# A change to a kernel

A Trainium2 kernel in raw Bass. Each change is traced through the code before it is run; then its result is given, and at the end why.

## The inputs

From the reference program:

~~~python
D_MODEL = 1024
BATCH = 1
SEQ = 256
DEPTH = 2
CONV_WIDTH = 512
CONV_K = 3
SSM_WIDTH = 512
SSM_GROUP = 16
SSM_GROUPS = SSM_WIDTH // SSM_GROUP
SSM_STATE = 64
DT_MIN = 0.001
DT_MAX = 0.1
ATTN_HEADS = 8
HEAD_DIM = 64
ATTN_WIDTH = ATTN_HEADS * HEAD_DIM
IDX_HEADS = 4
IDX_DIM = 64
TOPK_MAX = 256
Q_BLOCK = 128
ROPE_THETA = 10000.0
N_BRANCH = 3
D_FF_DENSE = 2816
N_EXPERTS = 8
TOP_K_EXPERTS = 2
D_FF_EXPERT = 3584
N_DENSE_LAYERS = (DEPTH + 1) // 2
N_MOE_LAYERS = DEPTH // 2
EPS = 1e-6
IN_SIZES = (CONV_WIDTH, CONV_WIDTH, CONV_WIDTH, SSM_WIDTH, ATTN_WIDTH, HEAD_DIM, HEAD_DIM,
            IDX_HEADS * IDX_DIM, IDX_DIM, IDX_HEADS, N_BRANCH * D_MODEL)
IN_COLS = sum(IN_SIZES)
kernel_name = "hybrid_conv_s5_dsa_moe_block"
~~~

The reference program's inputs, by name, type and shape:

~~~text
x: float32 [1, 256, 1024]
ln1_g: float32 [2, 1024]
w_in: float32 [2, 1024, 6084]
conv_w: float32 [2, 3, 512]
ssm_lam_re: float32 [2, 32, 64]
ssm_lam_im: float32 [2, 32, 64]
ssm_log_dt: float32 [2, 32]
ssm_b_re: float32 [2, 32, 64, 16]
ssm_b_im: float32 [2, 32, 64, 16]
ssm_c_re: float32 [2, 32, 16, 64]
ssm_c_im: float32 [2, 32, 16, 64]
ssm_d: float32 [2, 512]
ssm_w_glu: float32 [2, 512, 512]
q_norm_g: float32 [2, 64]
k_norm_g: float32 [2, 64]
w_out_a: float32 [2, 512, 1024]
w_out_b: float32 [2, 512, 1024]
w_out_c: float32 [2, 512, 1024]
w_o: float32 [2, 1024, 1024]
ln2_g: float32 [2, 1024]
ffn_w1: float32 [1, 1024, 2816]
ffn_w3: float32 [1, 1024, 2816]
ffn_w2: float32 [1, 2816, 1024]
router_w: float32 [1, 1024, 8]
moe_w1: float32 [1, 8, 1024, 3584]
moe_w3: float32 [1, 8, 1024, 3584]
moe_w2: float32 [1, 8, 3584, 1024]
~~~

## The kernel

This version passes the check below. Parts that the changes do not touch are left out, as marked.

~~~python
from contextlib import ExitStack
import numpy as np
import concourse.bass as bass
from concourse import mybir
ALU = mybir.AluOpType
ACT = mybir.ActivationFunctionType
F32 = mybir.dt.float32
F32R = mybir.dt.float32r
I32 = mybir.dt.int32
AX_X = mybir.AxisListType.X
P = 128
D = 1024
SEQ = 256
BLOCKS = SEQ // P
DEPTH = 2
KD = D // P
# ... lines 17 to 19 left out
GROUP = 16
STATE = 64
SCHUNKS = (SSM // GROUP) * STATE // P
# ... lines 23 to 27 left out
EXPERTS = 8
FF_EXPERT = 3584
EPS = 1e-6
SLOTS = 96
ROUNDS = -(-SEQ // SLOTS)
TILE = 32
TILES = SLOTS // TILE
NEG = -1e30
# ... lines 36 to 41 stand in the diff
RAW = 6
SPLIT = 3
# ... lines 44 to 53 stand in the diff
C_KV, C_Q, C_SU, C_AU, C_AC, C_AB, C_GA, C_OA, C_GC, C_OC, C_GB, C_GB2, C_GLU, C_GB3, C_OB, C_WO = (
    0, 2, 4, 6, 8, 10, 12, 16, 18, 22, 24, 26, 27, 28, 29, 31)
# ... lines 56 to 73 left out
def mixer_stream(w_in, w_out_a, w_out_b, w_out_c, w_glu, w_o, layer):
    wi = w_in[layer].rearrange("(k p) n -> p k n", p=P)
    stripe = lambda col, width: [(wi[:, 4 * h:4 * h + 4, col:col + width], (4, width)) for h in range(2)]
    rows = lambda w: [(w.rearrange("(k p) n -> p k n", p=P)[:, 2 * h:2 * h + 2, :], (2, D))
# ... lines 78 to 89 left out
    def step(self, ins):
        ins.then_inc(self.sem, 1)
        self.n += 1
    def join(self):
        self.eng.wait_ge(self.sem, self.n)
    def then(self, ins):
        self.step(ins)
        self.join()
def trunk(nc, x, gains, w_in, par, w_glu, w_out_a, w_out_b, w_out_c, w_o, rope, slot_ids, ffn_w1, ffn_w3, ffn_w2,
          router_w, moe_w1, moe_w3, moe_w2, table_store, out):
    with ExitStack() as ctx:
        def sb(name, shape, dt=F32, scope=ctx):
            return scope.enter_context(nc.sbuf_tensor(name, shape, dt))
        def sem(name):
            return ctx.enter_context(nc.semaphore(name))
        ps = ctx.enter_context(nc.psum_tensor("ps", [P, 8, HALF], F32))
        raw = sb("raw", [P, RAW, CHUNK])
# ... lines 107 to 115 left out
        ident = sb("ident", [P, P])
        ones = sb("ones", [P, P])
# ... lines 118 to 157 left out
        row_ofs = (row_of, keybias[0:SCHUNKS, :, :].rearrange("p b k -> p (b k)"))
# ... lines 159 to 168 stand in the diff
        with ExitStack() as dense_end:
            hid2_hi = sb("hid2_hi", [P, HALF], F32R, dense_end)
            sb("dense_gap", [P, 3 * HALF], F32, dense_end)
# ... lines 172 to 178 stand in the diff
        y_lo = sb("y_lo", [P, D], F32R, ffn)[0:SLOTS]
        router_sb = sb("router_sb", [P, KD, EXPERTS], F32, ffn)
        sel_r = sb("sel_r", [P, BLOCKS, EXPERTS], F32R, ffn)
        channel_gain = sb("channel_gain", [P, KD], F32, ffn)
        upper_r = sb("upper_r", [P, P], F32R, ffn)
        ones_r = sb("ones_r", [P, P], F32R, ffn)
        slot_id = sb("slot_id", [P, 2, P], F32, ffn)
        pick = sb("pick", [P, BLOCKS, P], F32, ffn)[:, :, 0:SLOTS]
        pickT = sb("pickT", [P, BLOCKS, P], F32R, ffn)[0:SLOTS]
# ... lines 188 to 193 left out
        most = sb("most", [P, 1], F32, ffn)
        most_i = sb("most_i", [1, 1], I32, ffn)
        token_of = sb("token_of", [P, 1], I32, ffn)
        token_id = sb("token_id", [P, BLOCKS], F32, ffn)
# ... lines 198 to 204 left out
        last_hidT = xgT_all[:, KD:2 * KD, :].rearrange("p k n -> p (k n)")[:, 0:WIDE]
        raw_full = [sem(f"raw_full{i}") for i in range(RAW)]
        hi_done, lo_done, used = sem("hi_done"), sem("lo_done"), sem("used")
# ... lines 208 to 226 left out
        S = {n: sem(n) for n in names}
# ... lines 228 to 232 left out
        def acc_before(rnd, e):
            return 1 + 2 * BLOCKS if rnd == 0 else ACC_FIRST + 4 * (EXPERTS * (rnd - 1) + e)
        def scattered_before(rnd, e):
# ... lines 236 to 241 stand in the diff
            k, w = shape
            return buf[:, n % (RAW if buf is raw else SPLIT), 0:k * w].rearrange("p (k n) -> p k n", k=k)
        def split_hi(act, n, turns=0, width=CHUNK):
            act.wait_ge(raw_full[n % RAW], 16 * (n // RAW + 1) + 16 * turns)
            if n >= NATIVE + SPLIT - 1:
                act.wait_ge(used, n - SPLIT + 1 + 6 * turns)
            act.activation(w_hi[:, n % SPLIT, 0:width], raw[:, n % RAW, 0:width], ACT.Copy)\
               .then_inc(hi_done, NATIVE + 1 if n == NATIVE else 1)
        def split_lo(dve, n, seen=None, width=CHUNK):
            dve.wait_ge(hi_done, n + 1 if seen is None else seen)
# ... lines 252 to 254 left out
        def value(eng, v):
            return v if isinstance(v, int) else eng.snap(v)
# ... lines 257 to 356 left out
        def s5_powers(eng, own, first=0, last=7):
# ... lines 358 to 371 left out
            for level in range(first, last):
# ... lines 373 to 390 left out
                last = eng.tensor_tensor(dst[:, 1, n:2 * n, :], by_re[:, 1], by_im[:, 0], ALU.add)
# ... lines 392 to 442 left out
        def state_at(q):
# ... lines 444 to 448 left out
            else:
                at = size * (q if q in (2, 3) else q - 4)
# ... lines 451 to 456 left out
        def flat(t):
            return t.rearrange("p a b -> p (a b)")
# ... lines 459 to 470 left out
        def _(sp):
            for b in range(BLOCKS):
                sp.dma_start(x_tok[:, b, :], x[0][b * P:(b + 1) * P, :]).then_inc(S[f"x_loaded{b}"], 16)
            def load(n, src, dst):
                if n >= RAW:
                    sp.wait_ge(used if n - RAW < NATIVE else lo_done, n - RAW + 1)
# ... lines 477 to 485 left out
            def load_at(n, turns, src, read=lo_done):
                free = value(sp, n - RAW + 1 + 6 * turns)
                sp.wait_ge(read, free)
                shape = tuple(src.shape[1:])
                sp.dma_start(slot_view(raw, n, shape), src).then_inc(raw_full[n % RAW], 16)
            def dense():
# ... lines 492 to 494 left out
                with sp.Fori(0, (DENSE_STRIPES - 1) // 2) as t:
                    for h in range(2):
                        m = n + 2 + 3 * h
                        col = sp.snap((2 * t + 1 + h) * DENSE_W)
                        row = sp.snap((2 * t + h) * 2)
# ... lines 500 to 503 left out
                load(last, w2d[:, 2 * (DENSE_STRIPES - 1):2 * DENSE_STRIPES, :], slot_view(raw, last, (2, D)))
            w1e = moe_w1[0].rearrange("e (k p) n -> p (e k) n", p=P)
            w3e = moe_w3[0].rearrange("e (k p) n -> p (e k) n", p=P)
            w2e = moe_w2[0].rearrange("e (k p) n -> p (e k) n", p=P)
            K2 = FF_EXPERT // P
# ... lines 509 to 535 stand in the diff
                    expert(e, False)
                expert(EXPERTS - 1, True)
            mixer(0)
# ... lines 539 to 543 left out
            with sp.If(most_tokens > SLOTS):
                for rnd in range(1, ROUNDS):
                    experts(rnd)
                sp.wait_ge(S["acc_done"], acc_before(ROUNDS, 0))
            for i in range(4):
                half, b = i // 2, i % 2
                cols = slice(half * HALF, (half + 1) * HALF)
                sp.wait_ge(S["acc_done"], acc_before(0, EXPERTS - 1) + i + 1)
# ... lines 552 to 555 left out
        def _(pe):
# ... lines 557 to 561 left out
            def whole_columns(n, bank, k0, width, first, last, blocks=range(BLOCKS)):
# ... lines 563 to 568 left out
                if BLOCKS - 1 in blocks:
                    mm.then_inc(used, 1)
            def whole_channels(n, bank, k0, first, last):
# ... lines 572 to 578 left out
                mm.then_inc(used, 1)
            def columns(n, bank, k0, nk, width, first, last, seen=None):
                pe.wait_ge(lo_done, n + 1 if seen is None else seen)
# ... lines 582 to 587 left out
                mm.then_inc(used, 1)
            def channels(n, bank, k0, x_hi, x_lo, first, last):
# ... lines 590 to 600 left out
                mm.then_inc(used, 1)
# ... lines 602 to 836 left out
                def stripe(c, bank, half, width=HALF):
                    if c0 + c + half < NATIVE:
                        whole_columns(c0 + c + half, bank, 4 * half, width, half == 0, half == 1)
                        return
                    columns(c0 + c + half, bank, 4 * half, 4, width, half == 0, half == 1)
# ... lines 842 to 1014 left out
            def dense():
                n0 = DENSE0
                def up(n, i, turns, parts=(0, 1)):
                    for which in parts:
                        bank, read = ((0, S["sil_done"]), (1, S["hid_done"]))[which]
                        if i is not None:
                            pe.wait_ge(read, i)
                        pe.wait_ge(lo_done, n + which + 1 + 6 * turns)
                        hi, lo = (slot_view(w, n + which, (KD, DENSE_W)) for w in (w_hi, w_lo))
                        for k in range(KD):
                            for c in range(DENSE_W // P):
                                dst = ps[:, bank, c * SEQ:(c + 1) * SEQ]
                                cols = slice(c * P, (c + 1) * P)
                                pe.matmul(dst, hi[:, k, cols], hT_hi[:, k, :], start=k == 0 and c == 0, stop=False,
                                          skip_group_check=True)
                                pe.matmul(dst, lo[:, k, cols], hT_hi[:, k, :], start=False, stop=False,
                                          skip_group_check=True)
                                mm = pe.matmul(dst, hi[:, k, cols], hT_lo[:, k, :], start=False, stop=k == KD - 1,
                                               skip_group_check=True)
                        mm.then_inc(used, 1)
# ... lines 1035 to 1037 left out
                def first_up():
# ... lines 1039 to 1041 left out
                    pe.wait_ge(lo_done, n0 + 1)
# ... lines 1043 to 1055 left out
                    mm.then_inc(used, 1)
# ... lines 1057 to 1062 left out
                pairs = (DENSE_STRIPES - 1) // 2
                def stripe(t, h, spread=False):
                    m = n0 + 2 + 3 * h
                    i = 2 * t + 1 + h
                    up(m, i, t)
                    if spread:
                        spread_a(1)
                    pe.wait_ge(S["hidT_lo_done"], i)
                    rows(m + 2, 0, x_hi, x_lo, False, False, bank=4, seen=m + 3 + 6 * t)
# ... lines 1072 to 1077 left out
                pe.wait_ge(S["hidT_lo_done"], DENSE_STRIPES - 1)
                two_rows(n0 + DENSE_CHUNKS - 2, ((x_hi, x_lo, 0), (last_hi, last_lo, 0)), 4, S["x_parts"],
                         DENSE_STRIPES)
            def route():
                def logits_of(b):
                    dst = ps[:, 0, b * EXPERTS:(b + 1) * EXPERTS]
                    for k in range(KD):
# ... lines 1085 to 1087 left out
                        mm = pe.matmul(dst, y_back[:, b, 0, tok], router_sb[:, k, :], start=b == 0 and k == 0,
                                       stop=k == KD - 1, skip_group_check=True)
# ... lines 1090 to 1092 left out
                        pe.matmul(ps[:, 3, :], hT_hi[:, 0, 0:P], hT_hi[:, 0:2, :].rearrange("p k t -> p (k t)"),
                                  start=True, stop=True, skip_group_check=True)
# ... lines 1095 to 1112 stand in the diff
                n0 = MOE0 + rnd * EXPERTS * MOE_CHUNKS
                e0 = rnd * EXPERTS
                i0 = DENSE_STRIPES + e0 * MOE_STRIPES
                def loaded(m, turns):
                    pe.wait_ge(raw_full[m % RAW], 16 * (m // RAW + 1) + 16 * turns)
                def four_tiles(bank, x_of, w, first, last, wide=WIDE):
                    rest = HALF - wide
                    for g in range(TILES):
                        pe.matmul(ps[tile_rows(g), bank, 0:wide], x_of(g), w[:, 0:wide], start=first, stop=last,
                                  skip_group_check=True, tile_position=(0, TILE * g))
                    for g in range(TILES):
                        mm = pe.matmul(ps[SLOTS:P, bank, g * rest:(g + 1) * rest], x_of(g), w[:, wide:HALF],
                                       start=first and g == 0, stop=last, skip_group_check=True,
                                       tile_position=(0, SLOTS))
                    return mm
# ... lines 1128 to 1163 stand in the diff
                        for chunk in range(2):
                            m = n + chunk
# ... lines 1166 to 1172 stand in the diff
                                mm.then_inc(used, 1)
                        if half == 0:
                            mm.then_inc(S["y_half"], 1)
                def gather(e):
                    pe.wait_ge(S["pick_done"], BLOCKS * (e0 + e + 1))
                    if rnd == 0:
                        pe.wait_ge(S["h_rows_made"], BLOCKS)
                    for k in range(KD):
                        for b in range(BLOCKS):
                            mm = pe.matmul(ps[:, 6 + k // 4, (k % 4) * P:(k % 4) * P + SLOTS],
                                           h_all[:, b, k * P:k * P + P], pick[:, b, :],
                                           start=k % 4 == 0 and b == 0, stop=b == 1, skip_group_check=True)
                        if k % 4 == 3:
                            mm.then_inc(S["gather_ps"], 1)
                def find_tokens(e):
# ... lines 1188 to 1194 stand in the diff
                    pe.wait_ge(S["xg_loaded"], 16 * (e0 + e))
                    for k in range(KD):
                        tr = pe.transpose(ps[:, 6 + k // 4, (k % 4) * P:(k % 4) * P + SLOTS],
                                          xg_tok[:, k * P:k * P + P], ident[0:SLOTS, 0:SLOTS])
                        if k % 4 == 3:
# ... lines 1200 to 1206 stand in the diff
                    pe.wait_ge(S["pickT_done"], scattered + 1)
# ... lines 1208 to 1214 stand in the diff
                                           stop=True, skip_group_check=True)
# ... lines 1216 to 1265 stand in the diff
                gather(0)
# ... lines 1267 to 1274 stand in the diff
                else:
                    with pe.Fori(0, EXPERTS - 1) as e:
# ... lines 1277 to 1292 left out
        def _(act):
# ... lines 1294 to 1316 left out
            def turned_hi(i, b, ready, bank, done, halves=(0, 1)):
                for half in halves:
                    act.wait_ge(ready, 4 * i + 2 * b + half + 1)
                    act.activation(turned_of(hT_hi, b, half), turned_ps(bank, b, half), ACT.Copy).then_inc(done, 1)
# ... lines 1321 to 1325 left out
            def sigmoid_gate(layer, c, k, half):
                act.wait_ge(used, MIX0[layer] + c + 2)
# ... lines 1328 to 1582 left out
            def silu(i, after, width=HALF):
                act.wait_ge(used, after)
                act.wait_ge(S["hid_done"], i)
                act.activation(sil[:, 0:width], ps[:, 0, 0:width], ACT.Silu).then_inc(S["sil_done"], 1)
            def dense():
                n = DENSE0
                def made_hi(i, rows_used):
                    act.wait_ge(S["hid_done"], i + 1)
                    if rows_used is not None:
                        act.wait_ge(used, rows_used)
                    act.activation(hidT_hi[:, :], hid[:, :], ACT.Copy).then_inc(S["hidT_hi_done"], 1)
# ... lines 1594 to 1626 left out
                act.wait_ge(S["hid_done"], i + 2)
                act.activation(hid2_hi[:, :], hid[:, :], ACT.Copy).then_inc(S["hidT_hi_done"], 1)
            def route():
                act.wait_ge(S["upper_made"], 1)
                act.activation(upper_r[:, :], upper[:, :], ACT.Copy).then_inc(S["triangle_done"], 1)
# ... lines 1632 to 1644 left out
            def choice_exp():
                act.wait_ge(S["top_r"], 1)
                act.activation(flat(rt[:, 2]), flat(rt[:, 1]), ACT.Exp).then_inc(S["exp_r"], 1)
            def experts(rnd):
                n0 = MOE0 + rnd * EXPERTS * MOE_CHUNKS
                e0 = rnd * EXPERTS
                i0 = DENSE_STRIPES + e0 * MOE_STRIPES
                def xg(e):
# ... lines 1653 to 1695 stand in the diff
                            y(e, 0)
                            y(e, 1)
                        return
                    if rnd == 0:
# ... lines 1700 to 1711 stand in the diff
            mixer(0)
# ... lines 1713 to 1722 left out
        def _(dve):
            own = Chain(dve, dve_step)
            def add(i, b, half, bank, after=None):
                if (b, half) == (1, 1):
                    dve.wait_ge(used, after)
# ... lines 1728 to 1800 left out
            def add_skip(layer, c):
                dve.wait_ge(S["y_ps"], 2 * layer + c // 2 + 1)
                at = (c % 2) * SEQ
# ... lines 1804 to 2058 left out
            def times_up(sil_seen, w3_used, turned, width=HALF, lows=None):
                dve.wait_ge(S["sil_done"], sil_seen)
                dve.wait_ge(used, w3_used)
                if turned is not None:
                    dve.wait_ge(S["hidT_ps"], turned)
                if lows is not None:
                    dve.wait_ge(S["hidT_lo_done"], lows)
                dve.tensor_tensor(hid[:, 0:width], sil[:, 0:width], ps[:, 1, 0:width], ALU.mult)\
                   .then_inc(S["hid_done"], 1)
            def dense():
# ... lines 2069 to 2084 left out
                with dve.Fori(0, (DENSE_STRIPES - 3) // 2) as t:
                    hi_at = [dve.snap(n + 7 + k + 1 + 6 * t) for k in range(6)]
                    w3_at = [dve.snap(n + 4 + 3 * h + 6 * t) for h in range(2)]
# ... lines 2088 to 2105 left out
                dve.tensor_tensor(hid2_lo[:, :], hid[:, :], hid2_hi[:, :].bitcast(F32), ALU.subtract)\
                   .then_inc(S["hidT_lo_done"], 1)
            def route():
# ... lines 2109 to 2125 left out
                lg, shifted_l, ex, gt, eq, rank, keep, _, tmp = (rt[:, k] for k in range(9))
# ... lines 2127 to 2133 left out
                first, second = (rt8[:, :, k:k + 1].broadcast_to([P, BLOCKS, EXPERTS]) for k in range(2))
# ... lines 2135 to 2138 left out
                dve.tensor_reduce(rts[:, 0, :], gt, AX_X, ALU.add).then_inc(S["top_r"], 1)
# ... lines 2140 to 2144 left out
                for b in range(BLOCKS):
                    own.step(dve.scalar_tensor_tensor(keep[:, b, :], rank[:, b, :], rts[:, 1, b:b + 1], eq[:, b, :],
                                                      ALU.is_le, ALU.mult))
                own.join()
                dve.tensor_tensor(flat(sel_r[:, :, :]), flat(keep), flat(gt), ALU.add).then_inc(S["picked"], 1)
                dve.wait_ge(S["picked"], 1)
# ... lines 2151 to 2157 stand in the diff
                ex, tmp = rt[:, 2], rt[:, 8]
                dve.wait_ge(S["exp_r"], 1)
                own.then(dve.tensor_tensor(flat(tmp), flat(ex), flat(sel_r[:, :, :]).bitcast(F32), ALU.mult))
                own.then(dve.tensor_reduce(rts[:, 2, :], tmp, AX_X, ALU.add))
# ... lines 2162 to 2171 stand in the diff
                dve.memset(rt8[:, :, :], 0.0).then_inc(S["y_taken"], 1)
            def pick_slots(e, rnd):
                for b in range(BLOCKS):
                    slot = slot_of[:, b, bass.ds(e, 1)]
                    ids = slot_id[:, 0, 0:SLOTS]
# ... lines 2177 to 2181 left out
            def experts(rnd):
                n0 = MOE0 + rnd * EXPERTS * MOE_CHUNKS
                e0 = rnd * EXPERTS
                i0 = DENSE_STRIPES + e0 * MOE_STRIPES
                def xg(e):
                    seen = value(dve, 2 * (e0 + e) + 2)
                    dve.wait_ge(S["gather_ps"], seen)
                    dve.tensor_copy(xgT[:, 4:8, :], quarters(ps[:, 7, :])[:, :, 0:SLOTS]).then_inc(S["xg_second"], 1)
# ... lines 2190 to 2211 stand in the diff
                                      y_hi[:, at + Y_WIDE:at + HALF].bitcast(F32), ALU.subtract)\
                       .then_inc(S["y_lo_done"], 1)
                def add_to_x(e, last=False):
                    e_at, a_at = value(dve, scattered_before(rnd, e) + 1), value(dve, acc_before(rnd, e))
# ... lines 2216 to 2219 left out
                    dve.wait_ge(S["acc_done"], a_at)
                    for half in range(2):
                        if last and half == 1:
# ... lines 2223 to 2229 stand in the diff
                    if (k, b) == (0, 0):
                        dve.wait_ge(S["y_loaded"], 16 * 2 * BLOCKS)
                    if k > 0:
                        dve.wait_ge(S["acc_done"], 1 + BLOCKS * k)
                    dve.scalar_tensor_tensor(x_tok[:, b, :], y_back[:, b, k, :], gate_of_choice[:, k, b:b + 1],
# ... lines 2235 to 2259 stand in the diff
                        y(e, 0)
                        if rnd == 0:
                            add_rows(1, 1)
                        y(e, 1)
# ... lines 2264 to 2270 stand in the diff
                        add_to_x(e)
                dve.wait_ge(S["router_loaded"], 48)
                pick_slots(0, rnd)
# ... lines 2274 to 2281 stand in the diff
            gate_sq = flat(gate[:, :, :]).rearrange("p (b h d) -> p b h d", b=BLOCKS, d=HD)[:, :, 0:10, :]
            mixer(0)
# ... lines 2284 to 2293 left out
        def _(pool):
            own = Chain(pool, pool_step)
            def constants():
                for t in (ident, causal):
                    own.step(pool.memset(t[:, :], 0.0))
                pool.memset(ones[:, :], 1.0).then_inc(S["consts"], 1)
# ... lines 2300 to 2510 left out
        rows = slice(STATE * odd, STATE * odd + STATE)
# ... lines 2512 to 2514 left out
        at = slice(32 * (j % 4) + GROUP * odd, 32 * (j % 4) + GROUP * odd + GROUP)
# ... lines 2516 to 2541 left out
~~~

## The check

Each version is built for the chip and then run in the instruction-level simulator with its race detector on. The run must end, and the outputs must be finite and agree with the reference within bounds. A version can fail by a data race, a semaphore race, a deadlock, NaN or inf, wrong values, a read of memory that it has not written, or a refusal by the build. The simulator fills memory that was never written with NaN and refuses most reads of bytes that still belong to an earlier tile.

## Change 1, to the kernel above

~~~diff
--- before.py
+++ after.py
@@ -36,6 +36,7 @@
 DEAD = -3e38
 HALF = 512
 WIDE = HALF * TILES // 4
+TOKEN_AT = HALF - 32
 Y_WIDE = WIDE + 4
 Y_REST = HALF - Y_WIDE
 CHUNK = 2048
@@ -44,10 +45,14 @@
 NATIVE = 6
 DENSE_W = 256
 DENSE_STRIPES = FF_DENSE // DENSE_W
-MOE_STRIPES = FF_EXPERT // HALF
+PAIR = 2 * HALF
+HALVES = (2, 2, 2, 1)
+MOE_STRIPES = len(HALVES)
+LAST = MOE_STRIPES - 1
 MIX_CHUNKS = 35
 DENSE_CHUNKS = 3 * DENSE_STRIPES
-MOE_CHUNKS = 6 * MOE_STRIPES
+MOE_CHUNKS = 6 * sum(HALVES)
+MOE_TURNS = MOE_CHUNKS // 6
 MIX0 = [0, MIX_CHUNKS + DENSE_CHUNKS]
 DENSE0 = MIX_CHUNKS
 MOE0 = 2 * MIX_CHUNKS + DENSE_CHUNKS
@@ -159,10 +164,14 @@
         mixed = h_tok
         scratch = probs
         ffn = ExitStack()
+        with ExitStack() as pairs:
+            sil_pair = sb("sil_pair", [P, 2 * WIDE], F32, pairs)
         sil = sb("sil", [P, HALF], F32, ffn)
         gain_ff = sb("gain_ff", [P, D], F32, ffn)
         zero_r = sb("zero_r", [P, P], F32R, ffn)
         upper = sb("upper", [P, P], F32, ffn)
+        with ExitStack() as pairs:
+            hid_pair = sb("hid_pair", [P, 2 * WIDE], F32, pairs)
         hid = sb("hid", [P, HALF], F32, ffn)
         hidT_hi = sb("hidT_hi", [P, HALF], F32R, ffn)
         hidT_lo = sb("hidT_lo", [P, HALF], F32R, ffn)
@@ -172,7 +181,7 @@
             hid2_lo = sb("hid2_lo", [P, HALF], F32R, dense_end)
         h_all = sb("h_all", [P, BLOCKS, D], F32, ffn)
         sb("low_gap", [P, HALF], F32, ffn)
-        hidT = sb("hidT", [P, 3 * HALF], F32, ffn)[:, 0:WIDE]
+        hidT = sb("hidT", [P, 3 * HALF], F32, ffn)[:, 0:2 * WIDE]
         xgT_all = sb("xgT", [P, 2 * KD, P], F32, ffn)
         xgT = xgT_all[:, 0:KD, 0:SLOTS]
         y_hi = sb("y_hi", [P, D], F32R, ffn)[0:SLOTS]
@@ -236,6 +245,8 @@
             return 0 if rnd == 0 else 1 + EXPERTS * (rnd - 1) + e
         def tile_rows(g):
             return slice(TILE * g, TILE * g + TILE)
+        def halves_of(t, halves):
+            return t[:, 0:halves * WIDE].rearrange("p (h n) -> p h n", h=halves)
         def quarters(t):
             return t.rearrange("p (k n) -> p k n", k=4)
         def slot_view(buf, n, shape):
@@ -509,27 +520,30 @@
             def experts(rnd):
                 n = MOE0 + rnd * EXPERTS * MOE_CHUNKS
                 def up(m, turns, w, e, t):
-                    col = value(sp, t * HALF)
-                    for half in range(2):
-                        row = value(sp, KD * e + 4 * half)
-                        load_at(m + half, turns, w[:, bass.ds(row, 4), bass.ds(col, HALF)], used)
+                    ks = 4 // HALVES[t]
+                    for c in range(KD // ks):
+                        row = value(sp, KD * e + ks * c)
+                        load_at(m + c, turns, w[:, bass.ds(row, ks), t * PAIR:t * PAIR + HALVES[t] * HALF], used)
                 def down(m, turns, e, t):
-                    for half in range(2):
-                        row = value(sp, K2 * e + 4 * t + 2 * half)
-                        load_at(m + half, turns, w2e[:, bass.ds(row, 2), :], used)
+                    for c in range(2 * HALVES[t]):
+                        row = value(sp, K2 * e + 8 * t + 2 * c)
+                        load_at(m + c, turns, w2e[:, bass.ds(row, 2), :], used)
                 def expert(e, last):
-                    with sp.Fori(1, MOE_STRIPES) as t:
-                        turns = MOE_STRIPES * e + t - 1
-                        up(n + 4, turns, w1e, e, t)
-                        up(n + 6, turns, w3e, e, t)
-                        down(n + 8, turns, e, t - 1)
-                    turns = MOE_STRIPES * e + MOE_STRIPES - 1
-                    if last:
-                        down(n + 4, turns, e, MOE_STRIPES - 1)
-                        return
-                    up(n + 4, turns, w1e, e + 1, 0)
-                    up(n + 6, turns, w3e, e + 1, 0)
-                    down(n + 8, turns, e, MOE_STRIPES - 1)
+                    turns = MOE_TURNS * e
+                    m = n + 8
+                    for t in range(1, MOE_STRIPES):
+                        up(m, turns, w1e, e, t)
+                        up(m + 2 * HALVES[t], turns, w3e, e, t)
+                        m += 4 * HALVES[t]
+                        down(m, turns, e, t - 1)
+                        m += 2 * HALVES[t - 1]
+                    if not last:
+                        up(m, turns, w1e, e + 1, 0)
+                        up(m + 4, turns, w3e, e + 1, 0)
+                        m += 8
+                    down(m, turns, e, LAST)
+                up(n, 0, w1e, 0, 0)
+                up(n + 4, 0, w3e, 0, 0)
                 up(n, 0, w1e, 0, 0)
                 up(n + 2, 0, w3e, 0, 0)
                 with sp.Fori(0, EXPERTS - 1) as e:
@@ -1095,18 +1109,18 @@
                 pe.wait_ge(S["router_scaled"], 1)
                 logits_of(0)
                 pe.wait_ge(S["upper_made"], 1)
-                pe.matmul(ps[:, 2, 24:25], upper[:, :], ones[:, 0:1], start=True, stop=True, skip_group_check=True)
+                pe.matmul(ps[:, 4, 24:25], upper[:, :], ones[:, 0:1], start=True, stop=True, skip_group_check=True)
                 turn_x(1, (1,))
                 logits_of(1).then_inc(S["logits_ps"], 1)
                 stay_awake(8)
                 pe.wait_ge(S["triangle_done"], 2)
                 pe.wait_ge(S["picked"], 1)
-                pe.matmul(ps[:, 2, 0:16], upper_r[:, :], sel_r[:, :, :].rearrange("p b e -> p (b e)"), start=False,
+                pe.matmul(ps[:, 4, 0:16], upper_r[:, :], sel_r[:, :, :].rearrange("p b e -> p (b e)"), start=False,
                           stop=False, skip_group_check=True)
-                pe.matmul(ps[:, 2, 8:16], ones_r[:, :], sel_r[:, 0, :], start=False, stop=True, skip_group_check=True)
-                pe.matmul(ps[:, 2, 16:24], ones_r[:, :], sel_r[:, 0, :], start=False, stop=False,
+                pe.matmul(ps[:, 4, 8:16], ones_r[:, :], sel_r[:, 0, :], start=False, stop=True, skip_group_check=True)
+                pe.matmul(ps[:, 4, 16:24], ones_r[:, :], sel_r[:, 0, :], start=False, stop=False,
                           skip_group_check=True)
-                pe.matmul(ps[:, 2, 16:24], ones_r[:, :], sel_r[:, 1, :], start=False, stop=True,
+                pe.matmul(ps[:, 4, 16:24], ones_r[:, :], sel_r[:, 1, :], start=False, stop=True,
                           skip_group_check=True).then_inc(S["rank_ps"], 1)
                 stay_awake(4)
             def experts(rnd):
@@ -1128,36 +1142,42 @@
                 def hidden_tile(t, c):
                     return lambda g: (t[:, c * P + TILE * g:c * P + TILE * g + TILE] if c < TILES else
                                       t[:, g * P + SLOTS:(g + 1) * P])
-                def up(n, which, i, turns, other_half=False):
+                def up(n, which, i, turns, halves, other_half=False):
                     pe.wait_ge(S["hid_done"] if which else S["sil_done"], i)
-                    for half in range(2):
-                        m = n + half
-                        if half == 1 and other_half:
+                    ks = 4 // halves
+                    for c in range(KD // ks):
+                        m = n + c
+                        if other_half and ks * c == 4:
                             pe.wait_ge(S["xg_second"], 1)
                         loaded(m, turns)
-                        for k in range(4):
-                            kk = 4 * half + k
-                            mm = four_tiles(which, lambda g: xgT[:, kk, tile_rows(g)],
-                                            slot_view(raw, m, (4, HALF))[:, k, :], kk == 0, kk == KD - 1)
+                        for k in range(ks):
+                            kk = ks * c + k
+                            w = slot_view(raw, m, (ks, HALF * halves))[:, k, :]
+                            for half in range(halves):
+                                mm = four_tiles(2 * which + half, lambda g: xgT[:, kk, tile_rows(g)],
+                                                w[:, half * HALF:(half + 1) * HALF], kk == 0, kk == KD - 1)
                         mm.then_inc(used, 1)
-                def turn_hidden(i):
+                def turn_hidden(i, halves):
                     pe.wait_ge(S["hid_done"], i + 1)
-                    for k in range(TILES):
-                        tr = pe.transpose(ps[:, 4, k * P:k * P + P], hid[:, k * P:k * P + P], ident[:, :])
+                    for half in range(halves):
+                        for k in range(TILES):
+                            at = half * WIDE + k * P
+                            tr = pe.transpose(ps[:, 6 + half, k * P:k * P + P], hid_pair[:, at:at + P], ident[:, :])
                     tr.then_inc(S["hidT_ps"], 1)
-                def down(n, i, turns, first=False, middle=None):
+                def down(n, i, turns, halves, first=False, middle=None):
                     pe.wait_ge(S["hidT_copied"], i - DENSE_STRIPES)
-                    for chunk in range(2):
+                    for chunk in range(2 * halves):
                         m = n + chunk
                         loaded(m, turns)
+                        turned = hidT[:, chunk // 2 * WIDE:(chunk // 2 + 1) * WIDE]
                         for k in range(2):
                             for half in range(2):
-                                mm = four_tiles(2 + half, hidden_tile(hidT, 2 * chunk + k),
+                                mm = four_tiles(4 + half, hidden_tile(turned, 2 * (chunk % 2) + k),
                                                 slot_view(raw, m, (2, D))[:, k, half * HALF:(half + 1) * HALF],
                                                 first and chunk == 0 and k == 0, False, Y_WIDE)
-                            if middle is not None and chunk == 0 and k == 0:
-                                middle()
                         mm.then_inc(used, 1)
+                        if middle is not None and chunk == 1:
+                            middle()
                 def last_down(n, i, turns):
                     pe.wait_ge(S["hidT_copied"], i - DENSE_STRIPES)
                     for half in range(2):
@@ -1166,7 +1186,7 @@
                             if half == 0:
                                 loaded(m, turns)
                             for k in range(2):
-                                mm = four_tiles(2 + half, hidden_tile(last_hidT, 2 * chunk + k),
+                                mm = four_tiles(4 + half, hidden_tile(last_hidT, 2 * chunk + k),
                                                 slot_view(raw, m, (2, D))[:, k, half * HALF:(half + 1) * HALF],
                                                 False, chunk == 1 and k == 1, Y_WIDE)
                             if half == 1:
@@ -1188,7 +1208,7 @@
                     pe.wait_ge(S["tokens_made"], 1)
                     pe.wait_ge(S["pick_done"], BLOCKS * (e0 + e + 1))
                     for b in range(BLOCKS):
-                        mm = pe.matmul(ps[0:SLOTS, 5, 0:1], pick[:, b, :], token_id[:, b:b + 1], start=b == 0,
+                        mm = pe.matmul(ps[0:SLOTS, 7, TOKEN_AT:TOKEN_AT + 1], pick[:, b, :], token_id[:, b:b + 1], start=b == 0,
                                        stop=b == 1, skip_group_check=True)
                     mm.then_inc(S["token_ps"], 1)
                 def turn_gathered(e):
@@ -1200,7 +1220,7 @@
                             tr.then_inc(S["gather_ps"], 1)
                 def turn_pick(e):
                     for b in range(BLOCKS):
-                        tr = pe.transpose(ps[0:SLOTS, 5, b * P:b * P + P], pick[:, b, :], ident[:, :])
+                        tr = pe.transpose(ps[0:SLOTS, 7, b * P:b * P + P], pick[:, b, :], ident[:, :])
                     tr.then_inc(S["pickT_ps"], 1)
                 def scatter(e, last):
                     scattered = scattered_before(rnd, e)
@@ -1208,7 +1228,7 @@
                     for half in range(2):
                         pe.wait_ge(S["y_lo_done"], 4 * scattered + 2 * half + 2)
                         for b in range(BLOCKS):
-                            dst = ps[:, 2 + half if b == 0 else 6 + half, :]
+                            dst = ps[:, 4 + half if b == 0 else 6 + half, :]
                             pe.matmul(dst, pickT[:, b, :], y_hi[:, half * HALF:(half + 1) * HALF], start=True,
                                       stop=False, skip_group_check=True)
                             mm = pe.matmul(dst, pickT[:, b, :], y_lo[:, half * HALF:(half + 1) * HALF], start=False,
@@ -1216,50 +1236,53 @@
                         if last and half == 0:
                             mm.then_inc(S["scatter_half"], 1)
                     mm.then_inc(S["scatter_ps"], 1)
-                def step(i, turns, middle=None, after=None):
-                    up(n0 + 4, 0, i + 1, turns)
-                    turn_hidden(i)
+                def step(n, i, turns, halves, turned, middle=None, after=None, free=None):
+                    up(n, 0, i + 1, turns, halves)
+                    if free is not None:
+                        pe.wait_ge(*free)
+                    turn_hidden(i, turned)
                     if middle is not None:
                         middle()
-                    up(n0 + 6, 1, i + 1, turns)
+                    up(n + 2 * halves, 1, i + 1, turns, halves)
                     if after is not None:
                         after()
                 def expert(e, last):
                     i = i0 + MOE_STRIPES * e
-                    turns = MOE_STRIPES * e
-                    step(i, turns)
+                    turns = MOE_TURNS * e
+                    n = n0 + 8
+                    scattered = scattered_before(rnd, e)
+                    step(n, i, turns, 2, 2, free=(S["acc_done"], acc_before(rnd, e)) if rnd > 0 else None)
                     if rnd == 0:
                         pe.wait_ge(S["y_taken"], 1 + 4 * e)
                     else:
                         pe.wait_ge(S["acc_done"], acc_before(rnd, e))
-                    down(n0 + 8, i + 1, turns, first=True)
-                    if last or rnd > 0:
+                    down(n + 8, i + 1, turns, 2, first=True)
+                    turns_pick = last or rnd > 0
+                    if turns_pick:
                         turn_pick(e)
-                    first = 2
-                    if rnd == 0 and not last:
-                        first = 3
-                        step(i + 1, turns + 1, middle=lambda: find_tokens(e + 1))
-                        down(n0 + 8, i + 2, turns + 1)
-                    with pe.Fori(first, MOE_STRIPES - 1) as t:
-                        step(i + t - 1, turns + t - 1)
-                        down(n0 + 8, i + t, turns + t - 1)
-                    t = MOE_STRIPES - 1
+                    n += 12
+                    step(n, i + 1, turns, 2, 2, middle=None if turns_pick else lambda: find_tokens(e + 1),
+                         free=(S["pickT_done"], scattered + 1) if turns_pick else None)
+                    down(n + 8, i + 2, turns, 2)
+                    n += 12
                     def next_tokens():
-                        if not last and rnd == 0:
-                            turn_gathered(e + 1)
-                        elif not last:
-                            pe.wait_ge(S["pickT_done"], scattered_before(rnd, e) + 1)
-                            gather(e + 1)
-                    step(i + t - 1, turns + t - 1, after=next_tokens)
-                    down(n0 + 8, i + t, turns + t - 1, middle=(lambda: turn_hidden(i + t)) if last else None)
+                        if not last:
+                            pe.wait_ge(S["hidT_copied"], i + 3 - DENSE_STRIPES)
+                            if rnd == 0:
+                                turn_gathered(e + 1)
+                            else:
+                                gather(e + 1)
+                    step(n, i + 2, turns, 1, 2, after=next_tokens)
+                    down(n + 4, i + 3, turns, 2, middle=(lambda: turn_hidden(i + 3, 1)) if last else None)
+                    n += 8
                     if last:
-                        last_down(n0 + 4, i + t + 1, turns + t)
+                        last_down(n, i + 4, turns)
                     else:
                         pe.wait_ge(S["xg_first"], e0 + e + 2)
                         pe.wait_ge(S["xg_second"], e0 + e + 2)
-                        step(i + t, turns + t)
-                        down(n0 + 8, i + t + 1, turns + t)
-                    if last or rnd > 0:
+                        step(n, i + 3, turns, 2, 1)
+                        down(n + 8, i + 4, turns, 1)
+                    if turns_pick:
                         scatter(e, last)
                 if rnd > 0:
                     pe.wait_ge(S["acc_done"], acc_before(rnd, 0))
@@ -1267,8 +1290,8 @@
                 pe.wait_ge(S["xg_first"], e0 + 1)
                 if rnd > 0:
                     pe.wait_ge(S["xg_second"], e0 + 1)
-                up(n0, 0, i0, 0, rnd == 0)
-                up(n0 + 2, 1, i0, 0)
+                up(n0, 0, i0, 0, 2, rnd == 0)
+                up(n0 + 4, 1, i0, 0, 2)
                 if rnd == 0:
                     for e in range(EXPERTS - 1):
                         expert(e, False)
@@ -1653,43 +1676,45 @@
                     act.wait_ge(S["gather_ps"], 2 * (e0 + e) + 1)
                     act.activation(xgT[:, 0:4, :], quarters(ps[:, 6, :])[:, :, 0:SLOTS], ACT.Copy)\
                        .then_inc(S["xg_first"], 1)
-                def up(i, t, turns):
-                    silu(i + t, n0 + 6 + 6 * turns, WIDE)
+                def silu_pair(i, after, halves):
+                    act.wait_ge(used, value(act, after))
+                    act.wait_ge(S["hid_done"], value(act, i))
+                    act.activation(halves_of(sil_pair, halves), ps[:, 0:halves, 0:WIDE], ACT.Silu)\
+                       .then_inc(S["sil_done"], 1)
                 def rows_out(e):
                     act.wait_ge(S["rows_stored"], 16 * e + 16)
                     rows = y_sb[:, :].rearrange("s (h n) -> s h n", h=2)
-                    act.activation(rows[:, :, 0:Y_WIDE], ps[0:SLOTS, 2:4, 0:Y_WIDE], ACT.Copy).then_inc(S["y_taken"], 1)
+                    act.activation(rows[:, :, 0:Y_WIDE], ps[0:SLOTS, 4:6, 0:Y_WIDE], ACT.Copy).then_inc(S["y_taken"], 1)
                     for g in range(TILES):
                         act.activation(rows[tile_rows(g), :, Y_WIDE:HALF],
-                                       ps[SLOTS:P, 2:4, g * Y_REST:(g + 1) * Y_REST],
+                                       ps[SLOTS:P, 4:6, g * Y_REST:(g + 1) * Y_REST],
                                        ACT.Copy).then_inc(S["y_taken"], 1)
                 def y(e, half):
                     at = half * HALF
                     moved = value(act, 6 * scattered_before(rnd, e) + 3 * half + 3)
-                    act.activation(y_hi[:, at:at + Y_WIDE], ps[0:SLOTS, 2 + half, 0:Y_WIDE], ACT.Copy)\
+                    act.activation(y_hi[:, at:at + Y_WIDE], ps[0:SLOTS, 4 + half, 0:Y_WIDE], ACT.Copy)\
                        .then_inc(S["y_hi_done"], 1)
                     for g in range(TILES):
                         act.activation(y_sb[tile_rows(g), at + Y_WIDE:at + HALF],
-                                       ps[SLOTS:P, 2 + half, g * Y_REST:(g + 1) * Y_REST], ACT.Copy)\
+                                       ps[SLOTS:P, 4 + half, g * Y_REST:(g + 1) * Y_REST], ACT.Copy)\
                            .then_inc(S["y_moved"], 1)
                     act.wait_ge(S["y_moved"], moved)
                     act.activation(y_hi[:, at + Y_WIDE:at + HALF], y_sb[:, at + Y_WIDE:at + HALF], ACT.Copy)\
                        .then_inc(S["y_hi_done"], 1)
                 def expert(e, last):
                     i = i0 + MOE_STRIPES * e
-                    turns = MOE_STRIPES * e
-                    up(i, 1, turns)
+                    n = n0 + 8 + MOE_CHUNKS * e
+                    silu_pair(i + 1, n + 4, 2)
                     if last or rnd > 0:
                         act.wait_ge(S["pickT_ps"], scattered_before(rnd, e) + 1)
-                        act.activation(flat(pickT[:, :, :]), ps[0:SLOTS, 5, 0:2 * P], ACT.Copy)\
+                        act.activation(flat(pickT[:, :, :]), ps[0:SLOTS, 7, 0:2 * P], ACT.Copy)\
                            .then_inc(S["pickT_done"], 1)
-                    with act.Fori(2, MOE_STRIPES) as t:
-                        up(i, t, turns + t - 1)
-                    t = MOE_STRIPES - 1
+                    silu_pair(i + 2, n + 16, 2)
+                    silu_pair(i + 3, n + 26, 1)
                     if not last:
                         xg(e + 1)
-                        up(i, t + 1, turns + t)
-                        act.wait_ge(used, n0 + 10 + 6 * (turns + t))
+                        silu_pair(i + 4, n + 36, 2)
+                        act.wait_ge(used, value(act, n + MOE_CHUNKS))
                         if rnd == 0:
                             rows_out(e)
                         else:
@@ -1700,12 +1725,12 @@
                         act.wait_ge(S["rows_stored"], 16 * EXPERTS)
                     act.wait_ge(S["y_half"], rnd + 1)
                     y(e, 0)
-                    act.wait_ge(used, n0 + 6 + 6 * (turns + t))
+                    act.wait_ge(used, value(act, n + MOE_CHUNKS - 8))
                     y(e, 1)
                 xg(0)
                 if rnd == 0:
                     choice_exp()
-                silu(i0, n0 + 2, WIDE)
+                silu_pair(i0, n0 + 4, 2)
                 with act.Fori(0, EXPERTS - 1) as e:
                     expert(e, False)
                 expert(EXPERTS - 1, True)
@@ -2151,7 +2176,7 @@
                 dve.memset(slot_of[:, :, :], -1.0).then_inc(S["acc_done"], 1)
                 dve.wait_ge(S["acc_done"], 1)
                 dve.wait_ge(S["rank_ps"], 1)
-                own.then(dve.tensor_tensor(flat(rank), ps[:, 2, 0:16], flat(sel_r[:, :, :]).bitcast(F32), ALU.mult))
+                own.then(dve.tensor_tensor(flat(rank), ps[:, 4, 0:16], flat(sel_r[:, :, :]).bitcast(F32), ALU.mult))
                 dve.tensor_scalar(slot_of[:, :, 0:EXPERTS], rank, -1.0, None, ALU.add).then_inc(S["slots_done"], 1)
                 dve.wait_ge(S["slots_done"], 1)
             def choice_gates():
@@ -2162,10 +2187,10 @@
                 own.then(dve.reciprocal(rts[:, 3, :], rts[:, 2, :]))
                 for b in range(BLOCKS):
                     own.step(dve.tensor_scalar(gate_of[:, b, :], tmp[:, b, :], rts[:, 3, b:b + 1], None, ALU.mult))
-                own.then(dve.tensor_reduce(most[:, :], ps[:, 2, 16:24], AX_X, ALU.max))
+                own.then(dve.tensor_reduce(most[:, :], ps[:, 4, 16:24], AX_X, ALU.max))
                 dve.tensor_copy(most_i[:, :], most[0:1, :]).then_inc(S["most_done"], 1)
-                own.step(dve.tensor_scalar(token_id[:, 0:1], ps[:, 2, 24:25], -1.0, None, ALU.add))
-                dve.tensor_scalar(token_id[:, 1:2], ps[:, 2, 24:25], float(P - 1), None, ALU.add)\
+                own.step(dve.tensor_scalar(token_id[:, 0:1], ps[:, 4, 24:25], -1.0, None, ALU.add))
+                dve.tensor_scalar(token_id[:, 1:2], ps[:, 4, 24:25], float(P - 1), None, ALU.add)\
                    .then_inc(S["tokens_made"], 1)
                 own.join()
                 dve.wait_ge(S["tokens_made"], 1)
@@ -2190,22 +2215,28 @@
                 def tokens(e):
                     seen = value(dve, e0 + e)
                     dve.wait_ge(S["token_ps"], seen)
-                    dve.tensor_copy(token_of[0:SLOTS, :], ps[0:SLOTS, 5, 0:1]).then_inc(S["token_done"], 1)
-                def hidden(seen, dst=hidT):
-                    dve.wait_ge(S["hidT_ps"], seen)
-                    dve.tensor_copy(dst, ps[:, 4, 0:WIDE]).then_inc(S["hidT_copied"], 1)
-                def stripe(i, t, turns):
-                    this = value(dve, i + t + 1)
-                    turned = value(dve, i + t - DENSE_STRIPES)
-                    w3_at = value(dve, n0 + 8 + 6 * turns)
-                    hidden(turned)
-                    times_up(this, w3_at, turned, WIDE)
+                    dve.tensor_copy(token_of[0:SLOTS, :], ps[0:SLOTS, 7, TOKEN_AT:TOKEN_AT + 1]).then_inc(S["token_done"], 1)
+                def hidden(seen, halves, dst=hidT):
+                    dve.wait_ge(S["hidT_ps"], value(dve, seen))
+                    dve.tensor_copy(halves_of(dst, halves), ps[:, 6:6 + halves, 0:WIDE]).then_inc(S["hidT_copied"], 1)
+                def times_pair(sil_seen, w3_used, turned, halves, lows=None):
+                    dve.wait_ge(S["sil_done"], value(dve, sil_seen))
+                    dve.wait_ge(used, value(dve, w3_used))
+                    if turned is not None:
+                        dve.wait_ge(S["hidT_ps"], value(dve, turned))
+                    if lows is not None:
+                        dve.wait_ge(S["hidT_lo_done"], lows)
+                    dve.tensor_tensor(halves_of(hid_pair, halves), halves_of(sil_pair, halves), ps[:, 2:2 + halves, 0:WIDE],
+                                      ALU.mult).then_inc(S["hid_done"], 1)
+                def stripe(at, w3_at, before, halves):
+                    hidden(at - DENSE_STRIPES, before)
+                    times_pair(at + 1, w3_at, at - DENSE_STRIPES, halves)
                 def y(e, half):
                     done = 4 * scattered_before(rnd, e) + 2 * half
                     first, second = value(dve, done + 1), value(dve, done + 2)
                     at = half * HALF
                     dve.wait_ge(S["y_hi_done"], first)
-                    dve.tensor_tensor(y_lo[:, at:at + Y_WIDE], ps[0:SLOTS, 2 + half, 0:Y_WIDE],
+                    dve.tensor_tensor(y_lo[:, at:at + Y_WIDE], ps[0:SLOTS, 4 + half, 0:Y_WIDE],
                                       y_hi[:, at:at + Y_WIDE].bitcast(F32), ALU.subtract).then_inc(S["y_lo_done"], 1)
                     dve.wait_ge(S["y_hi_done"], second)
                     dve.tensor_tensor(y_lo[:, at + Y_WIDE:at + HALF], y_sb[:, at + Y_WIDE:at + HALF],
@@ -2223,7 +2254,7 @@
                             dve.wait_ge(S["scatter_ps"], e_at)
                         for b in range(BLOCKS):
                             dst = x_tok[:, b, half * HALF:(half + 1) * HALF]
-                            dve.scalar_tensor_tensor(dst, ps[:, 2 + half if b == 0 else 6 + half, :],
+                            dve.scalar_tensor_tensor(dst, ps[:, 4 + half if b == 0 else 6 + half, :],
                                                      gate_of[:, b, bass.ds(e, 1)], dst, ALU.mult, ALU.add)\
                                .then_inc(S["acc_done"], 1)
                 def add_rows(k, b):
@@ -2235,25 +2266,20 @@
                                              x_tok[:, b, :], ALU.mult, ALU.add).then_inc(S["acc_done"], 1)
                 def expert(e, last):
                     i = i0 + MOE_STRIPES * e
-                    turns = MOE_STRIPES * e
-                    stripe(i, 1, turns)
+                    n = n0 + 8 + MOE_CHUNKS * e
+                    stripe(i + 1, n + 8, 2, 2)
                     if not last:
                         if rnd > 0:
                             dve.wait_ge(S["pickT_ps"], value(dve, scattered_before(rnd, e) + 1))
                         pick_slots(value(dve, e + 1), rnd)
-                    first = 2
+                    stripe(i + 2, n + 20, 2, 2)
                     if rnd == 0 and not last:
-                        first = 3
-                        stripe(i, 2, turns + 1)
                         tokens(e + 1)
-                    with dve.Fori(first, MOE_STRIPES - 1) as t:
-                        stripe(i, t, turns + t - 1)
-                    t = MOE_STRIPES - 1
                     if last and rnd == 0:
                         add_rows(0, 0)
-                    stripe(i, t, turns + t - 1)
+                    stripe(i + 3, n + 28, 2, 1)
                     if last:
-                        hidden(value(dve, i + t + 1 - DENSE_STRIPES), last_hidT)
+                        hidden(i + 4 - DENSE_STRIPES, 1, last_hidT)
                         if rnd == 0:
                             add_rows(0, 1)
                             add_rows(1, 0)
@@ -2264,7 +2290,7 @@
                         add_to_x(e, True)
                         return
                     xg(e + 1)
-                    stripe(i, t + 1, turns + t)
+                    stripe(i + 4, n + 40, 1, 2)
                     if rnd > 0:
                         y(e, 0)
                         y(e, 1)
@@ -2274,8 +2300,8 @@
                 xg(0)
                 if rnd == 0:
                     choice_gates()
-                times_up(i0 + 1, n0 + 4, i0 - DENSE_STRIPES if rnd else None, WIDE,
-                         lows=None if rnd else DENSE_STRIPES)
+                times_pair(i0 + 1, n0 + 8, i0 - DENSE_STRIPES if rnd else None, 2,
+                           lows=None if rnd else DENSE_STRIPES)
                 with dve.Fori(0, EXPERTS - 1) as e:
                     expert(e, False)
                 expert(EXPERTS - 1, True)
~~~

### Trace

1. The diff, hunk by hunk.
 - Constants: `TOKEN_AT` = 512-32 = 480, `PAIR` = 1024, `HALVES` = (2,2,2,1), `MOE_STRIPES` = 4, `MOE_CHUNKS` = 6*7 = 42, `MOE_TURNS` = 7.
 - SBUF: `sil_pair` over `sil`, `hid_pair` over `hid`, `hidT` widened to 2*`WIDE`, helper `halves_of`.
 - SP: `up`, `down` and `expert` rewritten, and two calls added before the loop; semaphores `used`, `raw_full`; buffer `raw`.
 - PE `route`: bank 2 becomes bank 4.
 - PE `experts`: up in banks 0-3, y in banks 4-5, turned hidden in banks 6-7, pick turns and token column in bank 7.
 - ACT: `silu_pair`; `rows_out` and `y` from banks 4-5; new `used` counts.
 - DVE: rank, max and token reads in bank 4; `hidden`, `times_pair`, `stripe`, `tokens` and `y` on the new banks.

2. Sizes. `WIDE` = 512*3//4 = 384, so each pair holds 768 fp32. `sil_pair` covers `sil` (512) and then 256 columns of `gain_ff`, since its scope closes before `sil` is allocated. `hid_pair` covers `hid` and 256 columns of `hidT_hi`. `hidT` keeps its 3*512 allocation and uses 768. No per-partition total grows. In round 0 the first `times_pair` waits `used` >= n0+8 and `hidT_lo_done` >= `DENSE_STRIPES`. Dense chunks have lower numbers than n0, so their reads of `hidT_hi` come before the overwrite. This closes for `hid_pair`. The readers of `gain_ff` are in left-out lines.

3. Chunk shapes. For two halves, `ks` = 4//2 = 2, so a slot is (2, 1024) = 2048 = `CHUNK`, and KD//ks = 4 chunks. For one half it is (4, 512), with 2 chunks. SP slices `t * PAIR : t * PAIR + HALVES[t] * HALF`: t=3 gives 3072:3584 = `FF_EXPERT`. PE views the slot as `(ks, HALF * halves)`, the same shape. Down takes rows 8t+2c, with t=3 ending at 24+2+2 = 28 = K2. These agree.

4. Chunk numbering inside an expert on SP, as offsets from n. m starts at 8. t=1: w1 8-11, w3 12-15, down(0) 16-19. t=2: 20-23, 24-27, down(1) 28-31. t=3: w1 32-33, w3 34-35, down(2) 36-39. Next expert's stripe 0: 40-43, 44-47; down(3) 48-49. The total from 8 is 42. PE: n0+8, down n0+16; n0+20, down n0+28; n0+32 with halves 1, w3 n0+34, down n0+36; n0+40, down n0+48. They agree, and 42 = 7 turns of 6 slots, matching `MOE_TURNS`. ACT and DVE counts: `silu_pair(i+1, n+4)` with n = n0+8 is after 12 chunks, the first up; `n+8` is after w3. The last pair, `n+36` and `n+40`, match chunks through 43 and 47. These close.

5. The SP prologue. The hunk adds `up(n, 0, w1e, 0, 0)` and `up(n + 4, 0, w3e, 0, 0)`, and below them, as unchanged context, stand `up(n, 0, w1e, 0, 0)` and `up(n + 2, 0, w3e, 0, 0)`. Are the old calls still run? They carry no minus sign, and the header counts 30 new lines, which includes them. So four calls run before `sp.Fori`.

6. Running them for round 0. n = `MOE0` = 2*35+33 = 103. Each `up` at t=0 now loads four chunks.
 - Call 1: 103..106 into slots 1,2,3,4, waiting `used` >= 98..101.
 - Call 2: 107, 108 into slots 5, 0; then 109 into slot 1, waiting `used` >= 104, and 110 into slot 2, waiting `used` >= 105. Those waits mean that PE has finished 103 and 104.
 - Call 3: 103 again into slot 1. `load_at` computes `n - RAW + 1` = 98, long met. Nothing else is waited for, so SP issues this DMA directly behind 109 and 110.
 Slot 1 now has two DMA writes in flight: chunk 109 (w3 rows) and the repeated 103 (w1 rows). What orders them? Only the SP queue, and the Trainium skill's DMA page says that two DMAs through the same engine or queue are not ordered; only a completion semaphore is. SP does not wait on `raw_full`. No line closes it.

7. Next trips. 104 again into slot 2, beside 110. 105 again into slot 3, waiting only `used` >= 100: PE has signalled 105 (chunks 103 and 104), and chunk 105 in slot 3 is what PE is reading, so the DMA write and the matmul read are unordered. Call 4, n+2 = 105..108 into slots 3,4,5,0, overwrites slots 3 and 4 once more and slots 5 and 0 that hold unread w3 chunks.

8. The semaphore side. PE's `loaded(109, 0)` waits `raw_full[1]` >= 16*(18+1) = 304. The increments of 109 and of the repeated 103 both go to `raw_full[1]` without order, so either can serve it: a semaphore race exists too. It concerns the PE wait that comes after chunks 103-108, while the overlapping writes exist as soon as SP issues the repeated DMA. Even without a detector, w1 rows would stand where w3 rows are expected.

9. The token column. `find_tokens` writes bank 7 at column 480. `gather` and `turn_gathered` use at most 384+96 = 480 exclusive, so bytes are disjoint. The bank is shared, though: `turn_hidden(i+1)` signals `hidT_ps`, DVE `hidden` may then read `ps[:, 6:8, 0:384]`, and PE goes straight to `middle()`, which waits only `tokens_made` and `pick_done`. `pick_slots(e+1)` precedes `stripe(i+2)` on DVE, so that wait does not follow the copy. The Trainium skill's PSUM page counts two engines on one bank and quadrant as a collision even at disjoint columns. This is a possible bank conflict.

10. Rest of the banks. The rank and token-base reads in bank 4 must precede the first down in bank 4: PE waits `y_taken` >= 1, which `dve.memset(rt8...)` signals after the reads in `choice_gates`. That closes. `turn_pick` in bank 7 follows `down`, which waited `hidT_copied`, and the next turn waits `pickT_done`: closed.

11. Forecast. The repeated prologue loads are certain on every schedule: two unordered DMA writes to raw slot 1, then DMA writes over slots being read. The double increments on `raw_full` are a second face, and the bank 7 conflict is only possible. A data race on `raw` is expected first, with a semaphore race as the nearest alternative.

Verdict before the run: it fails with a data race (chance of passing: 3 in 100).

### Result

The version failed with a data race.

~~~text
RaceCondition: Single-core race (core 0)
WRITE(raw) without proper synchronization with prior op WRITE(raw) that updates raw_full1 to 304, but this WRITE only waited on raw_full1 >= 288. Both are SDMA packets (numbered per (queue, engine) ring, over the whole run, in the order their producers registered them): prior is packets on HWDGE queue of SP (qSPDynamicHW) engines 0,1,2,3,4,5,6,7,8,9,10,11,12,13,14,15 (#112 on engine 0); current is packets on HWDGE queue of SP (qSPDynamicHW) engines 0,1,2,3,4,5,6,7,8,9,10,11,12,13,14,15 (#114 on engine 0): same ring (engine 0), but no packet from #112 up to (not including) #114 carries DMB or W [cut]
Prior Instruction I-267 :  SP DMACopy wait:S[used]>=104 out=[dt.float32@raw_set+2048:[[12288, 128], [1024, 2], [1, 1024]]] in=[dt.float32@moe_w3_set+1835008:[[3584, 128], [458752, 2], [1, 1024]]] queue=qSPDynamicHW mode=Copy oob_is_err=True cce_op=AluOpType.bypass single_packet=False ant_dge_precooked=True  update:S[raw_full1]+=16
Current Instruction I-271 :  SP DMACopy wait:S[used]>=98 out=[dt.float32@raw_set+2048:[[12288, 128], [1024, 2], [1, 1024]]] in=[dt.float32@moe_w1_set:[[3584, 128], [458752, 2], [1, 1024]]] queue=qSPDynamicHW mode=Copy oob_is_err=True cce_op=AluOpType.bypass single_packet=False ant_dge_precooked=True  update:S[raw_full1]+=16
~~~

## Trying a fix

Steps 5 and 6 found it: `I-267` is chunk 109 (w3, `used` >= 104), `I-271` the repeated chunk 103 (w1, `used` >= 98), both into raw slot 1 and both raising `raw_full1`. The stale `up(n, 0, ...)` and `up(n + 2, 0, ...)` must go, since the two new calls already load chunks 103 to 110.

~~~diff
--- before.py
+++ after.py
@@ -545,6 +545,4 @@
                 up(n, 0, w1e, 0, 0)
                 up(n + 4, 0, w3e, 0, 0)
-                up(n, 0, w1e, 0, 0)
-                up(n + 2, 0, w3e, 0, 0)
                 with sp.Fori(0, EXPERTS - 1) as e:
                     expert(e, False)
~~~

Each of chunks 103 to 110 is now loaded once, and `expert` goes on from n + 8, so every reload of a slot waits for the chunk six before it and `raw_full` rises once per chunk. The counts of 42 per expert agree on all engines. What remains is a fault that the first one hid: the bank 7 sharing of step 9, where only the bytes are disjoint, or a left-out reader of `gain_ff`. Passing is more likely. Chance of passing: 82 in 100.

The patched version failed with a data race.

~~~text
PsumBankConflict: PSUM bank conflict (core 0): DVE READ(ps) and the earlier PE WRITE(ps) both use PSUM bank 7, partitions 0-31, and nothing orders them: the earlier instruction is PE instruction #4593 and engine DVE is only synchronized with PE instructions through #4591. Two engines may not access one 2048-byte PSUM bank within the same 32-partition quadrant at the same time, reads included and whether or not their bytes overlap (here partitions 0-95 on PE and 0-127 on DVE): the bank is one single-ported RAM per partition and the hardware does not arbitrate. On trn2 the NEFF runs to completion and NRT reports TRAINIUM_NC_ERROR_TYPE_PSUM_COLLISION (NRT_EXEC_COMPLETED_WITH_ERR, code 1004), a colliding read can return corrupted data and a colliding Activation or DVE write is mostly dropped; measured for every pairing of a PE write, an Activation read or write and a DVE read or write in one block, clean across quadrants and across banks. Order the two with a semaphore wait, or put them on different banks. (neuron-cc's scheduler fences such pairs, in a pass concourse does not run; Tile s
~~~

### A second try, on top of the first

The first fault is gone; the conflict of step 9, which it hid, now shows. The message is cut. Its prior, PE #4593 on partitions 0-95, fits the second matmul of `find_tokens`: #4592 and #4593 follow the last transpose of `turn_hidden(i + 1)`, #4591, whose `hidT_ps` is all that DVE waits for before `hidden` reads `ps[:, 6:8, 0:384]`. The change moved the token column from bank 5 to bank 7, so disjoint bytes now share a bank. The same slip stands at the other end: `tokens(e + 1)` reads bank 7 after the multiply that raises `hid_done`, on which `turn_hidden(i + 2)` waits before it writes there. No bank is left free, so both orders are needed: `find_tokens` after `down(n + 8, i + 2, ...)`, which waits for `hidT_copied`, and `turn_hidden(i + 2)` after `token_done`.

~~~diff
--- before.py
+++ after.py
@@ -1260,7 +1260,8 @@
                         turn_pick(e)
                     n += 12
-                    step(n, i + 1, turns, 2, 2, middle=None if turns_pick else lambda: find_tokens(e + 1),
-                         free=(S["pickT_done"], scattered + 1) if turns_pick else None)
+                    step(n, i + 1, turns, 2, 2, free=(S["pickT_done"], scattered + 1) if turns_pick else None)
                     down(n + 8, i + 2, turns, 2)
+                    if not turns_pick:
+                        find_tokens(e + 1)
                     n += 12
                     def next_tokens():
@@ -1271,5 +1272,6 @@
                             else:
                                 gather(e + 1)
-                    step(n, i + 2, turns, 1, 2, after=next_tokens)
+                    step(n, i + 2, turns, 1, 2, after=next_tokens,
+                         free=None if turns_pick else (S["token_done"], e0 + e + 1))
                     down(n + 4, i + 3, turns, 2, middle=(lambda: turn_hidden(i + 3, 1)) if last else None)
                     n += 8
~~~

Both uses of bank 7 are now separated by semaphores. No cycle arises: DVE's second stripe needs `used` only up to the w3 chunks, which come before `down`, and then `tokens` needs only `find_tokens`, which precedes the new wait. The count e + 1 assumes that `token_done` rises once per `tokens` call, which left-out lines likely keep. The next gather still waits for `xg_loaded`. Later bank handovers in the printed lines have waits, so passing is likely. Chance of passing: 82 in 100.

The patched version passed the check.

The run confirms both patches together, though not on a chip. They cure both faults: each added order separates two engines in bank 7. The wait on `token_done` was not tested alone. Its count fits the printed `tokens`, but the try takes it that no left-out line raises it. Given up is the token lookup's place before the w3 matmuls. It could also stand after them with its own wait on `hidT_copied`. `step` keeps an unused `middle`.

## Why change 1 failed

The Trainium skill's DMA page decides the first fault: a shared ring does not order two DMA writes, while a wait on the first one's completion semaphore does. Before the change each chunk was loaded once, and the `used` wait in `load_at` held its write until PE had read the slot's previous chunk.

The bank rule cited in step 9 decides the second: two engines must be kept apart by bank and quadrant, not by address. Bank 5 for tokens and bank 4 for turned hidden rows had kept them apart.

A chip can be harmed by both: wrong weight rows can stand in a raw slot when PE reads it, and a colliding PSUM read can return wrong data with status 1004.

The trace in hindsight. Steps 5 and 6 decided the first result, and step 8 named the semaphore side of it.

Step 9's doubt about bank 7 was real: the run after the first patch reported a conflict there. The step named the copy in `hidden` against `find_tokens`, but not the other end, where `tokens` may still read the bank while `turn_hidden(i + 2)` writes it. The patched version orders both, through `hidT_copied` and `token_done`. Step 11 ranked this conflict as only possible, yet with the repeated loads gone it was enough to fail the version.

Step 2 left the readers of `gain_ff` to left-out lines, and no run reported one.

To carry over. When a diff replaces a loop's prologue loads, check whether the old calls remain as context, and run the buffer slots and wait values through both sets: a repeated load whose free-slot wait is long met can write over a slot that is still in flight or unread. When a diff moves a PSUM operand into a bank that another engine uses in the same quadrant, look for an order between the engines at both ends of its use, even where the bytes are disjoint.
